# A change to a kernel

A Trainium2 kernel in Tile. Each change is traced through the code before it is run; then its result is given, and at the end why.

## The inputs

From the reference program:

~~~python
D_MODEL = 1024
BATCH = 1
SEQ = 256
DEPTH = 2
N_EVEN = (DEPTH + 1) // 2
N_ODD = DEPTH // 2
RMS_EPS = 1e-6
GDN_HEADS = 4
GDN_DK = 128
GDN_DV = 128
GDN_QK_W = GDN_HEADS * GDN_DK
GDN_V_W = GDN_HEADS * GDN_DV
GDN_CONV = 4
GDN_CHUNK = 64
POOL_WINDOWS = (2, 4, 8, 16)
POOL_GROUPS = len(POOL_WINDOWS)
POOL_GROUP_W = 128
POOL_W = POOL_GROUPS * POOL_GROUP_W
EVEN_QKV = 2 * GDN_QK_W + GDN_V_W
EVEN_IN = EVEN_QKV + GDN_V_W + 2 * GDN_HEADS + POOL_W
EVEN_OUT = GDN_V_W + POOL_W
DIL_PATTERNS = ((128, 1), (512, 4), (2048, 16))
ATT_GROUPS = len(DIL_PATTERNS)
ATT_HEADS = 8
ATT_DH = 128
ATT_W = ATT_HEADS * ATT_DH
ODD_IN = ATT_GROUPS * 3 * ATT_W
ATT_BLOCK = 128
D_FF = 2816
FFN_CONV = 3
GRID_W = 64
CTX_LEN = 256
Q_BLOCK = 128
EPS = 1e-6
ROPE_THETA = 10000.0
A_HEADS = 6
A_KV_HEADS = 2
A_GROUP = A_HEADS // A_KV_HEADS
A_HEAD_DIM = 128
A_Q_WIDTH = A_HEADS * A_HEAD_DIM
A_KV_WIDTH = A_KV_HEADS * A_HEAD_DIM
B_GROUPS = 4
B_GROUP_DIM = 64
C_HEADS = 8
C_QK_DIM = 64
def setup_inputs(seed=0):
    out = dict(first_inputs(seed))
    for name, value in second_inputs(seed + 1).items():
        if name != "x":
            out[name + "_2"] = value
    return out
def setup_inputs(seed=0):
    import zlib
    import numpy as np
    out = dict(_drawn_inputs(seed))
    spreads = {}
    factors = {'norm_mix': 4.188,
     'norm_ffn': 3.589,
     'gdn_norm': 7.6,
     'att_q_norm': 8.0,
     'att_k_norm': 8.0,
     'ffn_conv_b': 8.0,
     'c_lambda_q2_2': 8.0,
     'c_lambda_k2_2': 8.0,
     'b_ada_2': 3.149,
     'a_q_gain_2': 8.0,
     'a_k_gain_2': 8.0,
     'b_gain_2': 4.051,
     'w_group_2': 3.149,
     'b_group_2': 8.0,
     'w_router_2': 3.728,
     'b_router_2': 7.594,
     'w_gate_2': 2.824}
    for name, (base, spread) in spreads.items():
        noise = np.random.default_rng([zlib.crc32(name.encode()), seed]).standard_normal(out[name].shape)
        drawn = base * np.exp(spread * noise) if base else spread * noise
        out[name] = jnp.asarray(drawn.astype(out[name].dtype))
    for name, factor in factors.items():
        out[name] = (out[name] * factor).astype(out[name].dtype)
    return out
~~~

## The kernel

This version passes the check below. Parts that the changes do not touch are left out, as marked.

~~~python
import math
from contextlib import ExitStack
import numpy as np
import concourse.bass as bass
import concourse.tile as tile
from concourse import mybir
from concourse._compat import with_exitstack
F32 = mybir.dt.float32
F32R = mybir.dt.float32r
I32 = mybir.dt.int32
AF = mybir.ActivationFunctionType
ALU = mybir.AluOpType
# ... lines 13 to 15 left out
P = 128
D = 1024
KT = 8
T = 256
NE = 16
FENCE = 0
LATER = 200
MORE = 3
PARTS = 2
# ... lines 25 to 31 left out
def _vec_layout():
    cols, at = {}, 0
# ... lines 34 to 47 left out
def _layout(parts):
    out, at = {}, 0
# ... lines 50 to 53 left out
def _rope_consts(dim):
    rows, grid = T // 64, 64
    row = np.broadcast_to(np.arange(rows, dtype=np.float32)[:, None], (rows, grid)).reshape(-1)
    col = np.broadcast_to(np.arange(grid, dtype=np.float32)[None, :], (rows, grid)).reshape(-1)
    half = dim // 2
# ... lines 59 to 62 left out
    for s, pos in ((0, row), (1, col)):
        ang = (pos[:, None] * inv).astype(np.float32)
        for h in range(2):
            at = s * half + h * q
# ... lines 67 to 88 left out
        same = (i[:, None] // (2 * b)) == (i[None, :] // (2 * b))
# ... lines 90 to 176 left out
        for n, kt, nk, cw in (("w_gate_2", 4, 2, 512), ("w_up_2", 4, 2, 512), ("w_down_2", 2, 2, 1024)):
# ... lines 178 to 182 left out
def kernel_body(ctx: ExitStack, tc: tile.TileContext, a: dict, out: bass.AP, dbg: dict):
    nc = tc.nc
    s_, g_, t_ = nc.scalar, nc.gpsimd, nc.tensor
    class Fenced:
        def __init__(self, eng):
            self.eng, self.last, self.bb, self.left = eng, None, None, 0
        def __getattr__(self, name):
            f = getattr(self.eng, name)
            def call(*args, **kw):
                r = f(*args, **kw)
                if self.left and self.bb is nc.cur_bb:
                    self.left -= 1
                    tc.add_manual_dep(r.ins, self.last.name,
# ... lines 196 to 199 left out
        def fence(self, r, n):
            self.last, self.bb, self.left = r.ins, nc.cur_bb, n
    v_ = Fenced(nc.vector)
    q_ = Fenced(nc.sync)
    cp = ctx.enter_context(tc.tile_pool(name="cp", bufs=1))
    sm = ctx.enter_context(tc.tile_pool(name="sm", bufs=4))
    ps = ctx.enter_context(tc.tile_pool(name="ps", bufs=3, space=PSUM))
    dr = ctx.enter_context(tc.tile_pool(name="dr", bufs=1, space=DRAM))
    uid = [0]
    def nm(s):
        uid[0] += 1
        return f"{s}_{uid[0]}"
    def psum(tag="acc"):
        return ps.tile([P, 512], F32, tag=tag, name=nm(tag), bufs={"acc": 2, "sc": 2, "tr": 4}[tag])
# ... lines 214 to 221 left out
    C = {k: kb[:, s:e] for k, (s, e) in lay.items()}
    V = {k: vec[:, s:e] for k, (s, e) in VEC.items()}
    ident = C["ident"]
# ... lines 225 to 234 left out
    W = {"raw": ctx.enter_context(tc.tile_pool(name="wr", bufs=4)),
         "hi": ctx.enter_context(tc.tile_pool(name="wh", bufs=3))}
    ada_pool = ExitStack()
    W["ada0"] = ada_pool.enter_context(tc.tile_pool(name="ada_p", bufs=1, side="right"))
    turn = [0]
    def load_raw(src, pool="raw"):
        e = src.shape[-1]
        if pool == "raw" and MORE and "more" in W:
            turn[0] += 1
            pool = "more" if turn[0] % (4 + MORE) < MORE else "raw"
        raw = W[pool].tile([P, 2048], F32, tag="raw", name=nm("raw"))
        W["last"] = q_.dma_start(raw[:, :e], src)
        return raw, e
    def load_late(dst, src):
        r = nc.sync.dma_start(dst, src)
        tc.add_manual_dep(r.ins, W["last"].ins.name,
                          mybir.DependencyInfo(mybir.DependencyClass.NoSync, mybir.DependencyReason.DATA),
                          reason="in the order of use")
    def split(re, pool="hi"):
        raw, e = re
        hi = W[pool].tile([P, 2048], F32R, tag="hi", name=nm("hi"))
        lo = W[pool].tile([P, 2048], F32R, tag="lo", name=nm("lo"))
        for i in range(PARTS):
            sl = slice(i * e // PARTS, (i + 1) * e // PARTS)
            s_.copy(hi[:, sl], raw[:, sl])
            v_.tensor_tensor(lo[:, sl], raw[:, sl], hi[:, sl].bitcast(F32), op=ALU.subtract)
# ... lines 261 to 276 stand in the diff
            return r
    ws_ = Stream()
    fetch = ws_.get
    def split_small(pool, name, src, n):
        raw = pool.tile([P, n], F32, name=nm(name))
        load_late(raw, src)
        hi = pool.tile([P, n], F32R, name=nm(name + "h"))
        lo = pool.tile([P, n], F32R, name=nm(name + "l"))
        s_.copy(hi, raw)
        v_.tensor_tensor(lo, raw, hi.bitcast(F32), op=ALU.subtract)
        return hi, lo
    def mm3(o, lh, ll, rh, rl, first, last):
        t_.matmul(o, lh, rh, start=first, stop=False)
        t_.matmul(o, lh, rl, start=False, stop=False)
        t_.matmul(o, ll, rh, start=False, stop=last)
    def block_fm(o, wh, wl, b, cw, kt, xh, xl, k0=0, first=True, last=True,
                 order=None):
        wh3 = wh.rearrange("p (k c) -> p k c", c=cw)
        wl3 = wl.rearrange("p (k c) -> p k c", c=cw)
        for i, k in enumerate(order or range(kt)):
            mm3(o, wh3[:, k, b * P:(b + 1) * P], wl3[:, k, b * P:(b + 1) * P], xh[:, k0 + k, :], xl[:, k0 + k, :],
                first and i == 0, last and i == kt - 1)
    def bcast_cols(o, col):
        t_.transpose(o, col.to_broadcast([P, P]), ident)
# ... lines 301 to 305 left out
    class Ada:
        def __init__(self, src, bias, vecs, need):
            self.src, self.bias, self.vecs, self.need = src, bias, vecs, need
            self.mods = [cp.tile([P, 48], F32, name=nm("mods")) for _ in vecs]
            self.at = 0
            self.rows = None
            self.pending = []
        def make_rows(self):
            self.rows = [W[f"ada{i}"].tile([P, D], F32, tag=f"row{i}", name=nm("row")) for i in range(len(self.vecs))]
            for vec_, row in zip(self.vecs, self.rows):
                for k4 in range(0, KT, 4):
                    pt = psum("tr")
                    for k in range(4):
                        bcast_cols(pt[:, k * P:(k + 1) * P], vec_[:, k4 + k:k4 + k + 1])
                    s_.copy(row[:, k4 * P:(k4 + 4) * P], pt)
        def flush(self):
            for i, sl in self.pending:
                v_.tensor_tensor(self.mods[i][:, sl], self.mods[i][:, sl], self.bias[:, sl], op=ALU.add)
            self.pending = []
        def step(self):
            if self.at >= 24:
                self.flush()
                return False
            if self.rows is None:
                self.make_rows()
            raw = load_raw(self.src[self.at])[0].rearrange("p (b d) -> p b d", b=2)
            act = [i for i in range(len(self.vecs)) if self.at < self.need[i]]
            for b in range(2):
                m = 2 * self.at + b
                w = raw[:, b, :]
                for i in act:
                    col = self.mods[i][:, m:m + 1]
                    if i == 0:
                        o = w if len(act) == 1 else W["ada1"].tile([P, D], F32, tag="junk", name=nm("junk"))
# ... lines 340 to 357 left out
    def pump_until(i, at=24):
# ... lines 359 to 366 left out
        def add(self, g):
            self.gens.append(g)
# ... lines 369 to 379 left out
    side = Side()
    def mod(i, which, c):
        return adas[i].mods[which][:, c * 8:(c + 1) * 8]
    def one_plus(sc, gain=None):
# ... lines 384 to 395 left out
        v_.tensor_scalar(vv, src, scale, eps, op0=ALU.mult, op1=ALU.add)
# ... lines 397 to 399 left out
        v_.tensor_tensor(tt, y, y, op=ALU.mult)
        v_.tensor_tensor(tt, tt, hh, op=ALU.mult)
        v_.scalar_tensor_tensor(y, tt, 1.5, y, op0=ALU.add, op1=ALU.mult)
        v_.tensor_tensor(tt, y, y, op=ALU.mult)
        v_.tensor_tensor(tt, tt, vv, op=ALU.mult)
        v_.tensor_scalar(pp, tt, 0.375, -1.25, op0=ALU.mult, op1=ALU.add)
        v_.tensor_tensor(tt, tt, pp, op=ALU.mult)
# ... lines 407 to 409 left out
    nq = ctx.enter_context(tc.tile_pool(name="nq", bufs=3))
    class Norm:
        def __init__(self, x):
            self.x, self.st, self.row = x, psum("tr"), None
        def feed(self, k):
            sq = nq.tile([P, T], F32, tag="sq" if k % 2 else "ntmp", name=nm("sq"))
            s_.activation(sq, self.x[:, k, :], AF.Square)
            for tb in range(2):
                t_.matmul(self.st[:, tb:tb + 1], sq[:, tb * P:(tb + 1) * P], ones[:, 0:1], start=(k + tb == 0),
# ... lines 419 to 424 left out
        def finish(self):
            y = rsqrt(self.st[:, 0:2], 2, 1.0 / D, 1e-6)
# ... lines 427 to 435 left out
    def norm_mod(nrm, A, B, hh, hl):
        row = nrm.finish().row
        tmps = {}
        for k in range(KT + 1):
# ... lines 440 to 443 left out
            if k > 0:
                v_.scalar_tensor_tensor(hl[:, k - 1, :], tmps.pop(k - 1), B[:, k - 1:k], hh[:, k - 1, :].bitcast(F32),
                                        op0=ALU.add, op1=ALU.subtract)
    def hilo(hi, lo, src):
        s_.copy(hi, src)
        v_.tensor_tensor(lo, src, hi.bitcast(F32), op=ALU.subtract)
    def proj_add(cat_h, cat_l, streams, each=None, order=None):
        nt = cat_h.shape[-1]
        for j in range(4):
            wh, wl = fetch()
            for b in range(2):
                o = psum("sc" if b else "acc")
                block_fm(o[:, :nt], wh, wl, b, 256, KT, cat_h, cat_l, order=order)
# ... lines 457 to 463 left out
    ws_.add(*[a["ev_in"][j] for j in range(10)], *[a["ev_out"][j] for j in range(4)])
    def add_ffn(l):
        ws_.add(*[a[f"up{l}"][j] for j in range(22)], *[a[f"down{l}"][j] for j in range(16)])
    add_ffn(0)
    for h in range(8):
        ws_.add(*[a["od_qk"][3 * h + j] for j in range(3)], *[a["od_v"][2 * h + j] for j in range(2)])
    ws_.add(*[a["od_out"][j] for j in range(4)])
    add_ffn(1)
# ... lines 472 to 486 stand in the diff
    for what, j in O2:
        ws_.add(a["o2_" + what][j])
    ws_.add(*[a["o2_out"][j] for j in range(4)])
    add_moe(1, STATIC[1])
    def where(tag):
        print("ADA", tag, [q.at for q in adas])
    bst = ExitStack()
    bap = bst.enter_context(tc.tile_pool(name="bap", bufs=1, side="right"))
# ... lines 495 to 501 left out
    with ExitStack() as st:
        eo = st.enter_context(tc.tile_pool(name="eo", bufs=1))
# ... lines 504 to 507 left out
        ep = st3.enter_context(tc.tile_pool(name="ep", bufs=1))
# ... lines 509 to 520 left out
        def gates():
            o = psum("sc")
            for k in range(KT):
                mm3(o[:8, :T], bah[:, k * 8:(k + 1) * 8], bal[:, k * 8:(k + 1) * 8], hh[:, k, :], hl[:, k, :], k == 0,
# ... lines 525 to 527 left out
            pt = psum("tr")
            for tb in range(2):
                t_.transpose(pt[:, tb * 8:tb * 8 + 8], baF[:, tb * P:(tb + 1) * P], ident[:8, :8])
            yield
            ba = ep.tile([P, 2, 8], F32, name="ba")
            v_.tensor_copy(ba.rearrange("p a b -> p (a b)"), pt[:, :16])
            s_.activation(beta, ba[:, :, 0:4], AF.Exp, scale=-1.0)
# ... lines 535 to 538 left out
            s_.activation(sp, sp, AF.Exp, scale=-1.0)
# ... lines 540 to 548 left out
            pt = psum("tr")
# ... lines 550 to 574 left out
        def w2k(name, tag, bufs=1):
# ... lines 576 to 590 left out
        def gdn():
# ... lines 592 to 661 left out
            pt = tr4(lambda h: qkv[:, 4 + h, 0:P])
# ... lines 663 to 682 left out
            for h2 in range(0, 4, 2):
                ob = psum("tr")
# ... lines 685 to 692 left out
        for j in range(10):
            wh, wl = fetch()
# ... lines 695 to 733 left out
        pt = psum("tr")
# ... lines 735 to 740 left out
        for g in range(0, 4, 2):
# ... lines 742 to 744 left out
            for i in range(2):
                sc, oi = V["pool_scale"][:, g + i:g + i + 1], o[:, i * T:(i + 1) * T]
# ... lines 747 to 762 left out
    W["ada1"] = ada_pool.enter_context(tc.tile_pool(name="ada_q", bufs=1, side="right"))
    where("mix0")
    dump("x_mix0", xT.rearrange("p k t -> p (k t)"))
    def ffn(l, nrm, ups, downs, each=None):
        with ExitStack() as st:
            fp = st.enter_context(tc.tile_pool(name=f"fp{l}", bufs=1))
            ah = fp.tile([P, 22, T], F32R, name=f"f_ah{l}")
            al = fp.tile([P, 22, T], F32R, name=f"f_al{l}")
# ... lines 771 to 776 left out
            for j in range(22):
                wh, wl = fetch()
# ... lines 779 to 796 left out
                at = fp.tile([P, T], F32, tag="at", name=nm("at"), bufs=2)
# ... lines 798 to 802 left out
            for m in range(8):
                o = psum()
                for half in range(2):
                    wh, wl = fetch()
# ... lines 807 to 815 left out
    with ExitStack() as st:
        op_ = st.enter_context(tc.tile_pool(name="odp", bufs=1))
# ... lines 818 to 827 left out
        def attend(h, qk, vv, stp):
# ... lines 829 to 848 left out
            def soft(qb, sps):
                nk = (qb + 1) * P
                sc = op_.tile([P, 3, T], F32, tag="s_sc", name=nm("sc"), bufs=2)[:, :, :nk]
# ... lines 852 to 879 left out
            def store(qb, oT):
                sl = slice(qb * P, (qb + 1) * P)
# ... lines 882 to 898 left out
        for h in range(8):
# ... lines 900 to 902 left out
            for j in range(3):
                wh, wl = fetch()
# ... lines 905 to 917 left out
            for i in range(2):
                wh, wl = fetch()
                w3h = wh.rearrange("p (k c) -> p k c", c=384)
                w3l = wl.rearrange("p (k c) -> p k c", c=384)
                for tb in range(2):
                    for k in range(4):
                        kt = i * 4 + k
# ... lines 925 to 930 left out
            side.drain()
            side.add(attend(h, qk, vv, stp))
        side.drain()
# ... lines 934 to 940 left out
    hp = cst.enter_context(tc.tile_pool(name="e2x", bufs=1, side="right"))
# ... lines 942 to 948 left out
    with ExitStack() as st:
        qp = st.enter_context(tc.tile_pool(name="e2p", bufs=1))
        cat = qp.tile([P, KT, 2 * T], F32, name="q_cat")
        hp = cst.enter_context(tc.tile_pool(name="e2h", bufs=1, side="right"))
# ... lines 953 to 955 left out
        hp = st2.enter_context(tc.tile_pool(name="e2k", bufs=1))
# ... lines 957 to 964 left out
        def w2k(name):
            return hp.tile([P, 2 * T], F32, tag="w2k", name=nm(name), bufs=4)
# ... lines 967 to 971 left out
        def head_raw(o, gain, hg):
# ... lines 973 to 975 left out
            pt = psum("tr")
# ... lines 977 to 1038 left out
        def unit(h, hg, rq, blocks):
# ... lines 1040 to 1052 left out
            for i in range(n):
                s_.activation(pe[:, i * nk:(i + 1) * nk], sp_[:, i * nk:(i + 1) * nk], AF.Exp,
                              scale=rq[:, tb0 + i:tb0 + i + 1], bias=mx[:, i:i + 1], accum_out=ls[:, i:i + 1])
# ... lines 1056 to 1073 left out
        def tok_proj(evac):
            wh, wl = fetch()
            w3h = wh.rearrange("p (k c) -> p k c", c=256)
            w3l = wl.rearrange("p (k c) -> p k c", c=256)
            for tb in (2, 3, 0, 1):
                xh, xl = (hhc, hlc) if tb > 1 else (hhl, hll)
                o = psum()
                tsl = slice(tb % 2 * P, (tb % 2 + 1) * P)
                for kt in range(KT):
                    mm3(o[:, :256], xh[:, kt, tsl], xl[:, kt, tsl], w3h[:, kt, :], w3l[:, kt, :], kt == 0, kt == 7)
                evac(tb, o[:, :256])
                side.tick(2)
        side.width = 4
        wh, wl = fetch()
        for b in range(2):
            o = project(wh, wl, b)
            side.add(keys(b, o))
            side.tick()
        tok_proj(lambda tb, o: s_.copy(vt[:, tb, :], o))
        pump(E2P[0])
        for j in range(3):
            wh, wl = fetch()
            for b in range(2):
                o = project(wh, wl, b)
                side.tick(3)
                side.add(query(2 * j + b, o))
                side.tick(3)
            pump(E2P[1])
            if j == 1:
                tok_proj(lambda tb, o: s_.copy(gf[:, :, tb, :], o.rearrange("p (m c) -> p m c", m=2)))
                side.add(fourier())
                pump(E2P[2])
        cst.close()
        qp = cst.enter_context(tc.tile_pool(name="e2c", bufs=1, side="right"))
        cath = qp.tile([P, KT, 2 * T], F32R, name="q_cath")
        catl = qp.tile([P, KT, 2 * T], F32R, name="q_catl")
        side.drain()
        st2.close()
        order = (0, 1, 2, 3, 6, 7, 4, 5)
        for k in order:
            hilo(cath[:, k, :], catl[:, k, :], cat[:, k, :])
        nrmx, nrmc = Norm(xT), Norm(ctxT)
        pump_until(2, 12)
        proj_add(cath, catl, [(xT, mod(2, 0, 2), 0, nrmx), (ctxT, mod(2, 1, 2), T, nrmc)],
                 each=lambda j: pump(E2P[3]), order=order)
        cst.close()
# ... lines 1120 to 1122 left out
    ada_pool.close()
    dump("x_mix2", xT.rearrange("p k t -> p (k t)"))
    dump("c_mix2", ctxT.rearrange("p k t -> p (k t)"))
    def moe(l, streams):
        n_static = STATIC[l]
        nt = T * len(streams)
        TB = nt // P
        NT = TB * NE
        NV = 2 * TB - 1
        hrows = dr.tile([nt, D], F32, name=f"hrows{l}")
        yrows = dr.tile([2 * nt, D], F32, name=f"yrows{l}")
        more = ExitStack()
        if MORE:
            W["more"] = more.enter_context(tc.tile_pool(name=f"wm{l}", bufs=MORE, side="right"))
        ms = ExitStack()
        mp = ms.enter_context(tc.tile_pool(name=f"mp{l}", bufs=1))
        idx = mp.tile([P, 2, NE], I32, name=f"idx{l}")
        gate = mp.tile([P, NE], F32, name=f"gate{l}")
        oidx = mp.tile([P, 2, NV], I32, name=f"oidx{l}")
# ... lines 1142 to 1147 stand in the diff
        def gather(dst, col):
# ... lines 1149 to 1154 stand in the diff
            ra = ra_.enter_context(tc.tile_pool(name=f"ra{l}", bufs=1))
            rw = ra.tile([P, KT, 20], F32, name=f"rw{l}")
            nc.scalar.dma_start(rw.rearrange("p k c -> p (k c)"), a[f"router{l}"])
            lt = psum()
            h32s = []
            for nrm, A, B, g in streams:
                nrm.finish()
            for i, (nrm, A, B, g) in enumerate(streams):
                h32 = ra.tile([P, KT, T], F32, tag="h32", name=nm("h32"), bufs=len(streams))
                h32s.append(h32)
# ... lines 1165 to 1168 left out
            ls = ra.tile([20, nt], F32, name=f"ls{l}")
            s_.copy(ls, lt[:20, :nt])
            lp = psum()
            for b in range(TB):
                t_.transpose(lp[:, b * 20:(b + 1) * 20], ls[:, b * P:(b + 1) * P], ident[:20, :20])
            for b in range(TB):
                with tc.high_priority(offset=-LATER):
                    h32, tb = h32s[b // 2], b % 2
                    hr = ra.tile([P, D], F32, tag="hr", name=nm("hr"), bufs=TB)
                    for k4 in range(0, KT, 4):
                        tr = psum("sc" if k4 else "tr")
                        for k in range(k4, k4 + 4):
                            t_.transpose(tr[:, (k - k4) * P:(k - k4 + 1) * P], h32[:, k, tb * P:(tb + 1) * P], ident)
                        s_.copy(hr[:, k4 * P:(k4 + 4) * P], tr)
                    nc.scalar.dma_start(hrows[b * P:(b + 1) * P, :], hr)
            ra_.close()
# ... lines 1185 to 1193 left out
            for k in range(2):
                v_.tensor_scalar(wq[:, 0, k], C["tok"][:, :TB], -NONE, None, op0=ALU.add)
                v_.tensor_scalar(wq[:, 1, k], C["tok"][:, :TB], 2.0, k - NONE, op0=ALU.mult, op1=ALU.add)
            lg = t3("lg", 20)
            tt(lg, lp[:, :TB * 20].rearrange("p (a b) -> p a b", a=TB),
               V["rbias"][:, None, l * 20:(l + 1) * 20].to_broadcast([P, TB, 20]), ALU.add)
            def first_hot(vals, n, iota, m, oh):
                v_.tensor_reduce(m, vals, AX.X, ALU.max)
                eq = t3("eq", n)
                tt(eq, vals, ext(m, n), ALU.is_equal)
                io = iota[:, None, :].to_broadcast([P, TB, n])
# ... lines 1205 to 1207 left out
                tt(oh, io, ext(f, n), ALU.is_equal)
            gm, goh = t2("gm"), t3("goh", 4)
            first_hot(lg[:, :, 0:4], 4, C["iota4"], gm, goh)
# ... lines 1211 to 1215 left out
            oh2 = rp.tile([P, 2, TB, NE], F32, name=f"oh{l}")
            m1, m2 = t2("m1"), t2("m2")
            first_hot(em, 16, C["iota16"], m1, oh2[:, 0])
            em2 = t3("em2", 16)
            v_.scalar_tensor_tensor(em2, oh2[:, 0], -2.0 * BIG, em, op0=ALU.mult, op1=ALU.add)
            first_hot(em2, 16, C["iota16"], m2, oh2[:, 1])
# ... lines 1222 to 1224 left out
            NB = TB * NE
            As2 = As.rearrange("p a e -> p (a e)")
            t_.matmul(pre[:, :NB], C["striu"], As2, start=True, stop=True)
            t_.matmul(pre[:, NB:2 * NB], ones, As2, start=True, stop=True)
            ge = t3("ge", 4)
            tt(ge, lg[:, :, 0:4], ext(gm, 4), ALU.subtract)
            s_.activation(ge, ge, AF.Exp)
            w1, w2 = wq[:, 2, 0], wq[:, 2, 1]
            tt(w2, m2, m1, ALU.subtract)
# ... lines 1234 to 1242 left out
            qq = rp.tile([P, 2 * TB, 3, NE], F32, name=f"qq{l}")
            for i in range(3):
                tt(qq[:, :, i, :], ohs, ext(wqs[:, i], NE), ALU.mult)
            tot = pre[:, NB:2 * NB].rearrange("p (a e) -> p a e", a=TB)
            cu = rp.tile([P, TB + 1, NE], F32, name=f"cu{l}")
# ... lines 1248 to 1250 left out
            rank = t3("rank", NE)
            tt(rank, pre[:, :NB].rearrange("p (a e) -> p a e", a=TB), cu[:, :TB], ALU.add)
            tmp = rp.tile([P, 2, TB, NE], F32, name=f"tmp{l}")
            tt(tmp, oh2, rank[:, None].to_broadcast([P, 2, TB, NE]), ALU.mult)
            rk = rp.tile([P, 2 * TB], F32, name=f"rk{l}")
            v_.tensor_reduce(rk, tmp.rearrange("p k t e -> p (k t) e"), AX.X, ALU.add)
            def table(place, q, n):
                pk = rp.tile([P, 2 * TB, P], F32, tag="pk", name=nm("pk"))
                tt(pk, C["iota"][:, None, :].to_broadcast([P, 2 * TB, P]), ext(place, P), ALU.is_equal)
                pt = psum("sc")[:, :n]
                for i in range(2 * TB):
                    t_.matmul(pt, pk[:, i, :], q[:, i], start=(i == 0), stop=(i == 2 * TB - 1))
                return pt
# ... lines 1264 to 1271 stand in the diff
            v_.tensor_copy(novi, nov)
            v_.tensor_scalar(novi, novi, 7, None, op0=ALU.arith_shift_right)
            v_.tensor_copy(nov, novi)
            cum = nov
            for s in (1, 2, 4, 8):
                nx = rp.tile([P, NE], F32, name=nm("cum"))
                v_.tensor_copy(nx[:, :s], cum[:, :s])
                tt(nx[:, s:], cum[:, s:], cum[:, :NE - s], ALU.add)
                cum = nx
            v_.tensor_scalar(ntot, cum[:, NE - 1:NE], float(n_static), None, op0=ALU.max)
            pos = rp.tile([P, TB - 1, NE], F32, name=f"pos{l}")
            for c in range(1, TB):
                ok = rp.tile([P, NE], F32, name=nm("ok"))
                v_.tensor_scalar(ok, nov, float(c), 1000.0, op0=ALU.is_lt, op1=ALU.mult)
                tt(ok, ok, cum, ALU.add)
                tt(ok, ok, nov, ALU.subtract)
                v_.tensor_scalar(pos[:, c - 1, :], ok, float(c - 1), None, op0=ALU.add)
# ... lines 1289 to 1294 left out
            nov_n = (TB - 1) * NE
            sel = rp.tile([P, 2 * TB, TB - 1, NE], F32, name=f"sel{l}")
            for c in range(1, TB):
                oc = rp.tile([P, 2 * TB], F32, name=nm("oc"))
                v_.tensor_scalar(oc, ck, float(c), None, op0=ALU.is_equal)
                tt(sel[:, :, c - 1, :], ohs, ext(oc, NE), ALU.mult)
# ... lines 1301 to 1304 left out
            pt = table(rm, qo.rearrange("p a i n -> p a (i n)"), 3 * nov_n)
            tab = rp.tile([P, 4, nov_n], F32, name=f"tab{l}")
            v_.tensor_copy(tab[:, 0:3].rearrange("p a n -> p (a n)"), pt)
            v_.tensor_scalar(tab[:, 3].rearrange("p (c e) -> p c e", e=NE),
                             C["iota16"][:, None, :].to_broadcast([P, TB - 1, NE]), 16.0, None, op0=ALU.add)
            otab = rp.tile([P, 4, NV], F32, name=f"otab{l}")
            pos3 = pos.rearrange("p c e -> p (c e)")[:, None, :].to_broadcast([P, 4, nov_n])
            for j in range(NV):
                pick = rp.tile([P, 4, nov_n], F32, tag="pick", name=nm("pick"), bufs=2)
                v_.scalar_tensor_tensor(pick, pos3, float(j), tab, op0=ALU.is_equal, op1=ALU.mult)
                v_.tensor_reduce(otab[:, :, j], pick, AX.X, ALU.add)
            v_.tensor_scalar(oidx, otab[:, 0:2, :], NONE, None, op0=ALU.add)
            v_.tensor_copy(ogate, otab[:, 2, :])
            v_.tensor_copy(oexp, otab[:, 3, :])
        xs_ = ExitStack()
        wx = xs_.enter_context(tc.tile_pool(name=f"wx{l}", bufs=1))
        wo_ = ExitStack()
        wk = wo_.enter_context(tc.tile_pool(name=f"wk{l}", bufs=1, side="right"))
        def transpose_in(xg):
            xh = wx.tile([P, KT, P], F32R, tag="xh", name=nm("xh"), bufs=2)
            xl = wx.tile([P, KT, P], F32R, tag="xl", name=nm("xl"), bufs=2)
            for k4 in range(0, KT, 4):
                tr = psum("tr")
                for k in range(k4, k4 + 4):
                    t_.transpose(tr[:, (k - k4) * P:(k - k4 + 1) * P], xg[:, k * P:(k + 1) * P], ident)
                sl = slice(k4, k4 + 4)
                hilo(xh[:, sl, :].rearrange("p a b -> p (a b)"), xl[:, sl, :].rearrange("p a b -> p (a b)"), tr)
            return xh, xl
        def up_proj(xin, get):
            o = psum()
            for i in range(2):
                w = get()
                w3h = w[0].rearrange("p (k c) -> p k c", c=512)
                w3l = w[1].rearrange("p (k c) -> p k c", c=512)
                for k in range(4):
                    kt = 4 * i + k
                    mm3(o, xin[0][:, kt, :], xin[1][:, kt, :], w3h[:, k, :], w3l[:, k, :], kt == 0, kt == 7)
            return o
        def act_in(pg, pu):
            sg = wk.tile([P, 512], F32, tag="sg", name=nm("sg"), bufs=2)
            s_.activation(sg, pg, AF.Silu)
            v_.tensor_tensor(sg, pu, sg, op=ALU.mult)
            return sg
        def act_t(sg):
            tr = psum("tr")
            for k in range(4):
                t_.transpose(tr[:, k * P:(k + 1) * P], sg[:, k * P:(k + 1) * P], ident)
            ah = wk.tile([P, 4, P], F32R, tag="ah", name=nm("ah"), bufs=2)
# ... lines 1353 to 1360 stand in the diff
                w3h = w[0].rearrange("p (k c) -> p k c", c=1024)
                w3l = w[1].rearrange("p (k c) -> p k c", c=1024)
                for half in range(2):
                    c0 = half * 512
                    for k in range(2):
# ... lines 1366 to 1375 stand in the diff
        def late_src(j):
            regs = []
            def src(i):
                if not regs:
                    regs.append(nc.sync.value_load(oexp[0:1, j:j + 1], min_val=0, max_val=NE - 1))
                return dyn_src(regs[0])(i)
            return src
        tiles = [dict(g=idx[:, 0, e:e + 1], s=idx[:, 1, e:e + 1], w=gate[:, e:e + 1]) for e in range(NE)]
# ... lines 1384 to 1435 stand in the diff
        out_norms = []
# ... lines 1437 to 1453 stand in the diff
                      (nrmc, one_plus(mod(2, 1, 4)), mod(2, 1, 3), mod(2, 1, 5))])
# ... lines 1455 to 1464 stand in the diff
        norm_mod(nrmc, one_plus(mod(3, 1, 1)), mod(3, 1, 0), hh[:, :, T:], hl[:, :, T:])
        small = dp.tile([P, 6], F32, name="small")
        lam2, el, nlam, hg = small[:, 0:2], small[:, 2:4], small[:, 4:5], small[:, 5:6]
        lv = V["lam"].rearrange("p (a b) -> p a b", b=2)
        v_.tensor_tensor(lam2, lv[:, :, 0], lv[:, :, 1], op=ALU.mult)
        pt = psum("tr")
        t_.matmul(pt[:, 0:2], ones, lam2, start=True, stop=True)
        s_.activation(el, pt[:, 0:2], AF.Exp)
        v_.scalar_tensor_tensor(nlam, el[:, 1:2], LAM_INIT, el[:, 0:1], op0=ALU.subtract, op1=ALU.subtract)
        v_.tensor_scalar(hg, V["head_gain"], 1.0 - LAM_INIT, None, op0=ALU.mult)
        vt = dp.tile([P, 4, D], F32, name="o_v")
        qks = dp.tile([P, 8, 3 * T], F32, name="o_qk")
        done = [0] * 8
        turns = [0]
        def attend(h):
# ... lines 1480 to 1484 left out
            u = dp.tile([P, 2 * T], F32, tag="pe0", name=nm("ru"), bufs=3)
# ... lines 1486 to 1490 left out
            oS = dp.tile([P, 2, P], F32, tag="oS", name=nm("oS"), bufs=3)
            for qb in range(2):
                side.add(unit(h, qb, qk, oS))
        def unit(h, qb, qk, oS):
            while not ready[min(h // 2, 2)]:
# ... lines 1496 to 1498 left out
            for m in range(2):
                sp_ = psum(("sc", "tr")[turns[0] % 2])
                r0 = 64 * m
                t_.matmul(sp_, qk[r0:r0 + 64, qb * P:(qb + 1) * P], qk[r0:r0 + 64, T:], start=True, stop=True)
                sps.append(sp_)
# ... lines 1504 to 1506 left out
            pes = [dp.tile([P, 512], F32, tag=f"pe{m}", name=nm("pe"), bufs=3 - m) for m in range(2)]
# ... lines 1508 to 1510 left out
            for m in range(2):
                s_.activation(pes[m], sps[m], AF.Exp, scale=0.125, bias=mx[:, m:m + 1], accum_out=ls[:, m:m + 1])
# ... lines 1513 to 1518 left out
            for kb_ in range(4):
                t_.transpose(tr[:, kb_ * P:(kb_ + 1) * P], pes[0][:, kb_ * P:(kb_ + 1) * P], ident)
            pT = dp.tile([P, 4, P], F32, tag="pT3", name=nm("pT"), bufs=PT3)
            s_.copy(pT.rearrange("p a b -> p (a b)"), tr)
            yield
            while not ready[h // 2]:
# ... lines 1525 to 1529 left out
            done[h] += 1
            if done[h] == 2:
                side.add(finish(h, qk, oS))
        def finish(h, qk, oS):
            sq = dp.tile([P, 2, P], F32, tag="osq", name=nm("osq"), bufs=1)
# ... lines 1535 to 1546 left out
            for qb in range(2):
                v_.tensor_scalar(oS[:, qb, :], oS[:, qb, :], fin[:, qb:qb + 1], None, op0=ALU.mult)
                t_.transpose(o[:, qb * P:(qb + 1) * P], oS[:, qb, :], ident)
            s_.activation(qk[:, :T], o[:, :T], AF.Copy, scale=hg)
        side.width = 4
        ready = [False] * 4
        for what, j in O2:
            wh, wl = fetch()
            if what == "v":
                w3h = wh.rearrange("p (k c) -> p k c", c=256)
                w3l = wl.rearrange("p (k c) -> p k c", c=256)
                for tb in range(4):
                    o = psum()
                    tsl = slice(tb * P, (tb + 1) * P)
                    for kt in range(KT):
                        mm3(o[:, :256], hh[:, kt, tsl], hl[:, kt, tsl], w3h[:, kt, :], w3l[:, kt, :], kt == 0, kt == 7)
                    s_.copy(vt[:, tb, j * 256:(j + 1) * 256], o[:, :256])
                    side.tick(O2T[0])
                ready[j] = True
                continue
            for b in range(2):
                o = psum()
                if what == "q":
                    block_fm(o[:, :T], wh, wl, b, 256, KT, hh[:, :, :T], hl[:, :, :T])
                    s_.copy(qks[:, 2 * j + b, :T], o[:, :T])
                else:
                    block_fm(o, wh, wl, b, 256, KT, hh, hl)
                    s_.copy(qks[:, 2 * j + b, T:], o)
# ... lines 1575 to 1581 stand in the diff
        for h in range(8):
            hilo(cath[:, h, :], catl[:, h, :], qks[:, h, :T])
        nrm = Norm(xT)
        proj_add(cath, catl, [(xT, mod(3, 0, 2), 0, nrm)])
        hst.close()
    dump("x_mix3", xT.rearrange("p k t -> p (k t)"))
    nrm, = moe(1, [(nrm, one_plus(mod(3, 0, 4)), mod(3, 0, 3), mod(3, 0, 5))])
    row = nrm.finish().row
    for k in range(KT):
        v_.scalar_tensor_tensor(xT[:, k, :], xT[:, k, :], V["final"][:, k:k + 1], row[:, :T], op0=ALU.mult,
                                op1=ALU.mult)
# ... lines 1593 to 1598 stand in the diff
    import concourse.tile as _tile
    nc = _bacc.Bacc("TRN2", target_bir_lowering=False, num_devices=1)
    aps = {n: nc.dram_tensor(f"in_{n}_dram", v.shape, mybir.dt.from_np(v.dtype), kind="ExternalInput").ap()
           for n, v in arrays.items()}
    o = nc.dram_tensor("out_0_dram", (P, KT * T), F32, kind="ExternalOutput").ap()
    dbg = {n: nc.dram_tensor(n, s, F32, kind="ExternalOutput").ap() for n, s in (dbg_shapes or {}).items()}
    with _tile.TileContext(nc, schedule_with_timeline_sim=True) as tc:
        kernel_body(tc, aps, o, dbg)
    return nc
def kernel(**inputs):
# ... lines 1609 to 1613 left out
    return np.ascontiguousarray(y.transpose(2, 1, 0)).reshape(1, T, D)
~~~

## The check

Each version is built for the chip and then run in the instruction-level simulator with its race detector on. The run must end, and the outputs must be finite and agree with the reference within bounds. A version can fail by a data race, a semaphore race, a deadlock, NaN or inf, wrong values, a read of memory that it has not written, or a refusal by the build. The simulator fills memory that was never written with NaN and refuses most reads of bytes that still belong to an earlier tile. Tile gives a tile its slot at its first write; tiles of one tag take their slots in the order in which the code first writes them, while other ready work may be reordered; a deadlock over slots is found when the kernel is built.

## Change 1, to the kernel above

~~~diff
--- before.py
+++ after.py
@@ -261,16 +261,24 @@
         return hi[:, :e], lo[:, :e]
     class Stream:
         def __init__(self):
-            self.seq, self.done, self.at, self.ready, self.stops = [], 0, 0, {}, []
+            self.seq, self.done, self.at, self.loaded, self.ready, self.stops = [], 0, 0, {}, {}, []
         def add(self, *srcs):
             self.seq += srcs
         def stop(self):
             self.stops.append(len(self.seq))
+        def load(self, i):
+            if i not in self.loaded:
+                src = self.seq[i]
+                self.loaded[i] = load_raw(src() if callable(src) else src)
+            return self.loaded[i]
+        def preload(self, n):
+            for i in range(self.done, self.done + n):
+                self.load(i)
         def get(self):
             end = min([s + EXTRA for s in self.stops if s > self.at] + [len(self.seq)])
             while self.done < min(self.at + 3, end):
-                src = self.seq[self.done]
-                self.ready[self.done] = split(load_raw(src() if callable(src) else src))
+                self.load(self.done)
+                self.ready[self.done] = split(self.loaded.pop(self.done))
                 self.done += 1
             r = self.ready.pop(self.at)
             self.at += 1
@@ -472,15 +480,17 @@
     ws_.add(a["e2_qk"][0], a["e2_vf"][0], a["e2_qk"][1], a["e2_qk"][2], a["e2_vf"][1], a["e2_qk"][3],
             *[a["e2_out"][j] for j in range(4)])
     dyn = {}
+    def tile_order(n_static):
+        return [*range(NE - LATE), *range(NE, NE + n_static), *range(NE - LATE, NE)]
     def add_moe(l, n_static):
-        n = NE + n_static
         def src(j, i):
             return a[f"moe{l}"][j, i] if j < NE else (lambda: dyn[(l, j - NE)](i))
-        for j in range(n + 1):
-            if j < n:
+        order = tile_order(n_static)
+        for j, p in zip(order + [None], [None] + order):
+            if j is not None:
                 ws_.add(*[src(j, i) for i in range(4)])
-            if j > 0:
-                ws_.add(*[src(j - 1, i) for i in range(4, 6)])
+            if p is not None:
+                ws_.add(*[src(p, i) for i in range(4, 6)])
     STATIC = (3, 2)
     add_moe(0, STATIC[0])
     ws_.stop()
@@ -1142,6 +1152,7 @@
         ogate = mp.tile([P, NV], F32, name=f"ogate{l}")
         oexp = mp.tile([P, NV], I32, name=f"oexp{l}")
         ntot = mp.tile([P, 1], I32, name=f"ntot{l}")
+        ltok = mp.tile([P, LATE], F32, name=f"ltok{l}")
         xgs = [mp.tile([P, D], F32, name=f"xg{l}_{i}") for i in range(4)]
         for t in xgs:
             g_.memset(t, 0.0)
@@ -1149,6 +1160,9 @@
             g_.indirect_dma_start(out=dst, out_offset=None, in_=hrows,
                                   in_offset=bass.IndirectOffsetOnAxis(ap=col, axis=0), bounds_check=nt - 1,
                                   oob_is_err=False)
+        def scatter(src, col):
+            g_.indirect_dma_start(out=yrows, out_offset=bass.IndirectOffsetOnAxis(ap=col, axis=0), in_=src,
+                                  in_offset=None, bounds_check=2 * nt - 1, oob_is_err=False)
         with ExitStack() as rs:
             rp = rs.enter_context(tc.tile_pool(name=f"rp{l}", bufs=1, side="right"))
             ra_ = ExitStack()
@@ -1264,8 +1278,11 @@
             pt = table(rk, qq.rearrange("p a i e -> p a (i e)"), 3 * NE)
             v_.tensor_scalar(idx, pt[:, :2 * NE].rearrange("p (i e) -> p i e", i=2), NONE, None, op0=ALU.add)
             v_.tensor_copy(gate, pt[:, 2 * NE:])
+            v_.tensor_scalar(ltok, pt[:, NE - LATE:NE], NONE, None, op0=ALU.add)
             for j in range(3):
                 gather(xgs[j], idx[:, 0, j:j + 1])
+            for e in range(NE - LATE, NE):
+                scatter(xgs[3], idx[:, 1, e:e + 1])
             nov = rp.tile([P, NE], F32, name=f"nov{l}")
             novi = rp.tile([P, NE], I32, name=f"novi{l}")
             v_.tensor_scalar(nov, cu[:, TB], -1.0, 0.0, op0=ALU.add, op1=ALU.max)
@@ -1353,8 +1370,7 @@
             al = wk.tile([P, 4, P], F32R, tag="al", name=nm("al"), bufs=2)
             hilo(ah.rearrange("p a b -> p (a b)"), al.rearrange("p a b -> p (a b)"), tr)
             return ah, al
-        def down_proj(act, get, gcol, scol):
-            ob = wk.tile([P, D], F32, tag="ob", name=nm("ob"), bufs=2)
+        def down_proj(act, get, gcol):
             po = [psum("sc"), psum("sc")]
             for i in range(2):
                 w = get()
@@ -1366,10 +1382,27 @@
                         kt = 2 * i + k
                         mm3(po[half], act[0][:, kt, :], act[1][:, kt, :], w3h[:, k, c0:c0 + 512],
                             w3l[:, k, c0:c0 + 512], kt == 0, kt == 3)
+            return po
+        def out_rows(po, gcol, scol):
+            ob = wk.tile([P, D], F32R, tag="ob", name=nm("ob"), bufs=2).bitcast(F32)
             for half in range(2):
                 s_.activation(ob[:, half * 512:(half + 1) * 512], po[half], AF.Copy, scale=gcol)
-            g_.indirect_dma_start(out=yrows, out_offset=bass.IndirectOffsetOnAxis(ap=scol, axis=0), in_=ob,
-                                  in_offset=None, bounds_check=2 * nt - 1, oob_is_err=False)
+            scatter(ob, scol)
+        def out_late(po, gcol, e):
+            oh = wk.tile([P, D], F32R, tag="ob", name=nm("ob"), bufs=2)
+            ol = wk.tile([P, D], F32R, tag="ol", name=nm("ol"), bufs=2)
+            for half in range(2):
+                sl = slice(half * 512, (half + 1) * 512)
+                s_.activation(oh[:, sl], po[half], AF.Copy, scale=gcol)
+                v_.scalar_tensor_tensor(ol[:, sl], po[half], gcol, oh[:, sl].bitcast(F32), op0=ALU.mult,
+                                        op1=ALU.subtract)
+            return oh, ol
+        def place_late(i):
+            at = wk.tile([P, TB, P], F32R, tag="at", name=nm("at"), bufs=LATE)
+            for tb in range(TB):
+                v_.tensor_scalar(at[:, tb, :], C["iota"], float(tb * P), ltok[:, i:i + 1], op0=ALU.add,
+                                 op1=ALU.is_equal)
+            return at.rearrange("p a b -> p (a b)")
         wsrc = a[f"moe{l}"]
         def dyn_src(reg):
             return lambda i: wsrc[bass.ds(reg, 1), i].rearrange("o p f -> (o p) f")
@@ -1384,52 +1417,72 @@
         for j in range(n_static):
             tiles.append(dict(g=oidx[:, 0, j:j + 1], s=oidx[:, 1, j:j + 1], w=ogate[:, j:j + 1]))
             dyn[(l, j)] = late_src(j)
+        order = tile_order(n_static)
+        tiles = [tiles[j] for j in order]
         n = len(tiles)
         tiles[0]["xin"] = transpose_in(xgs[0])
+        def more_tiles():
+            n_t = nc.values_load(ntot[0:1, 0:1], min_val=n_static, max_val=NV)
+            with tc.For_i(n_static, n_t, 1) as c:
+                col = wk.tile([P, 2], I32, tag="col", name=nm("col"), bufs=1)
+                gcol = wk.tile([P, 1], F32, tag="gcol", name=nm("gcol"), bufs=1)
+                g_.tensor_copy(col[:, 0:1], oidx[:, 0, bass.ds(c, 1)])
+                g_.tensor_copy(col[:, 1:2], oidx[:, 1, bass.ds(c, 1)])
+                g_.tensor_copy(gcol, ogate[:, bass.ds(c, 1)])
+                src = dyn_src(nc.sync.value_load(oexp[0:1, bass.ds(c, 1)], min_val=0, max_val=NE - 1))
+                def part(i, c0):
+                    raw = wk.tile([P, 512], F32, tag="sg", name=nm("lraw"), bufs=2)
+                    nc.sync.dma_start(raw, src(i)[:, c0:c0 + 512])
+                    w = wk.tile([P, 2, 512], F32R, tag="ol", name=nm("lw"), bufs=2)
+                    hilo(w[:, 0, :], w[:, 1, :], raw)
+                    return w[:, 0, :], w[:, 1, :]
+                def up(i0):
+                    o = psum()
+                    for kt in range(KT):
+                        wh, wl = part(i0 + kt // 4, kt % 4 * 512)
+                        mm3(o, xin[0][:, kt, :], xin[1][:, kt, :], wh, wl, kt == 0, kt == 7)
+                    return o
+                gather(xgs[3], col[:, 0:1])
+                xin = transpose_in(xgs[3])
+                pg, pu = up(0), up(2)
+                ah, al = act_t(act_in(pg, pu))
+                po = [psum("sc"), psum("sc")]
+                for kt in range(4):
+                    for half in range(2):
+                        wh, wl = part(4 + kt // 2, kt % 2 * 1024 + half * 512)
+                        mm3(po[half], ah[:, kt, :], al[:, kt, :], wh, wl, kt == 0, kt == 3)
+                out_rows(po, gcol, col[:, 1:2])
+        late = []
         for j in range(n + 1):
             t = tiles[j] if j < n else None
             p = tiles[j - 1] if j > 0 else None
+            if j == LOOP_AT:
+                p["act"] = act_t(p["sg"])
+                ws_.preload(4 + MORE)
+                more_tiles()
             if t is not None:
                 pg = up_proj(t["xin"], fetch)
-            if p is not None:
+            if p is not None and j != LOOP_AT:
                 p["act"] = act_t(p["sg"])
             if t is not None:
                 pu = up_proj(t["xin"], fetch)
                 t["sg"] = act_in(pg, pu)
-                if j + 3 < n:
-                    gather(xgs[(j + 3) % 4], tiles[j + 3]["g"])
+                if 3 <= j + 2 < n:
+                    gather(xgs[(j + 2) % 4], tiles[j + 2]["g"])
                 if j + 1 < n:
                     tiles[j + 1]["xin"] = transpose_in(xgs[(j + 1) % 4])
             if p is not None:
-                down_proj(p["act"], fetch, p["w"], p["s"])
-        W.pop("more", None)
-        wo_.close()
-        more.close()
-        wk = xs_.enter_context(tc.tile_pool(name=f"wz{l}", bufs=1, side="right"))
-        W["loop"] = xs_.enter_context(tc.tile_pool(name=f"lp{l}", bufs=1))
-        n_t = nc.values_load(ntot[0:1, 0:1], min_val=n_static, max_val=NV)
-        with tc.For_i(n_static, n_t, 1) as c:
-            col = wk.tile([P, 2], I32, tag="col", name=nm("col"), bufs=1)
-            gcol = wk.tile([P, 1], F32, tag="gcol", name=nm("gcol"), bufs=1)
-            g_.tensor_copy(col[:, 0:1], oidx[:, 0, bass.ds(c, 1)])
-            g_.tensor_copy(col[:, 1:2], oidx[:, 1, bass.ds(c, 1)])
-            g_.tensor_copy(gcol, ogate[:, bass.ds(c, 1)])
-            src = dyn_src(nc.sync.value_load(oexp[0:1, bass.ds(c, 1)], min_val=0, max_val=NE - 1))
-            order = iter(range(6))
-            def get():
-                return split(load_raw(src(next(order)), "loop"), "loop")
-            gather(xgs[3], col[:, 0:1])
-            xin = transpose_in(xgs[3])
-            pg = up_proj(xin, get)
-            pu = up_proj(xin, get)
-            down_proj(act_t(act_in(pg, pu)), get, gcol, col[:, 1:2])
-        xs_.close()
-        wk = ms.enter_context(tc.tile_pool(name=f"yk{l}", bufs=1))
+                po = down_proj(p["act"], fetch, p["w"])
+                if j - 1 < n - LATE:
+                    out_rows(po, p["w"], p["s"])
+                else:
+                    i = j - 1 - (n - LATE)
+                    late.append((*out_late(po, p["w"], i), place_late(i)))
         yys = []
         for b in range(TB):
-            yys.append(wk.tile([P, 2, D], F32, name=nm("yy")))
-            r = nc.sync.dma_start(yys[b], yrows[2 * b * P:2 * (b + 1) * P, :].rearrange("(t k) d -> t k d", k=2))
-        q_.fence(r, 8)
+            yys.append(load_raw(yrows[2 * b * P:2 * (b + 1) * P, :].rearrange("(t k) d -> t (k d)", k=2))[0]
+                       .rearrange("p (k d) -> p k d", k=2))
+        q_.fence(W["last"], 8)
         for b in range(TB):
             eng = g_ if b > 1 else v_
             eng.tensor_tensor(yys[b][:, 0, :], yys[b][:, 0, :], yys[b][:, 1, :], op=ALU.add)
@@ -1437,17 +1490,33 @@
         for i, (nrm, A, B, g) in enumerate(streams):
             x = nrm.x
             new = Norm(x)
-            for k2 in range(0, KT, 2):
-                o = psum("sc" if k2 % 4 else "acc").rearrange("p (a b t) -> p a b t", a=2, b=2)
+            banks = [psum(("acc", "tr", "sc")[(k + i) // 2]).rearrange("p (k t) -> p k t", k=2) for k in range(4)]
+            for b, o in enumerate(banks):
                 for k in range(2):
+                    d = slice((2 * b + k) * P, (2 * b + k + 1) * P)
                     for tb in range(2):
-                        t_.transpose(o[:, k, tb, :], yys[2 * i + tb][:, 0, (k2 + k) * P:(k2 + k + 1) * P], ident)
+                        t_.matmul(o[:, k, tb * P:(tb + 1) * P], yys[2 * i + tb][:, 0, d], ident, start=(k + tb == 0),
+                                  stop=False)
+                    for oh, ol, at in late[:-1]:
+                        t_.matmul(o[:, k, :], oh[:, d], at[:, i * T:(i + 1) * T], start=False, stop=False)
+                        t_.matmul(o[:, k, :], ol[:, d], at[:, i * T:(i + 1) * T], start=False, stop=False)
+            oh, ol, at = late[-1]
+            for b, o in enumerate(banks):
                 for k in range(2):
-                    kk_ = k2 + k
-                    v_.scalar_tensor_tensor(x[:, kk_, :], o[:, k].rearrange("p b t -> p (b t)"), g[:, kk_:kk_ + 1],
-                                            x[:, kk_, :], op0=ALU.mult, op1=ALU.add)
+                    kk_ = 2 * b + k
+                    d = slice(kk_ * P, (kk_ + 1) * P)
+                    t_.matmul(o[:, k, :], oh[:, d], at[:, i * T:(i + 1) * T], start=False, stop=False)
+                    t_.matmul(o[:, k, :], ol[:, d], at[:, i * T:(i + 1) * T], start=False, stop=(k == 1))
+                for k in range(2):
+                    kk_ = 2 * b + k
+                    v_.scalar_tensor_tensor(x[:, kk_, :], o[:, k, :], g[:, kk_:kk_ + 1], x[:, kk_, :], op0=ALU.mult,
+                                            op1=ALU.add)
                     new.feed(kk_)
             out_norms.append(new)
+        W.pop("more", None)
+        wo_.close()
+        more.close()
+        xs_.close()
         ms.close()
         return out_norms
     nrmx, nrmc = moe(0, [(nrmx, one_plus(mod(2, 0, 4)), mod(2, 0, 3), mod(2, 0, 5)),
@@ -1455,10 +1524,10 @@
     dump("x_moe0", xT.rearrange("p k t -> p (k t)"))
     dump("c_moe0", ctxT.rearrange("p k t -> p (k t)"))
     with ExitStack() as st:
-        dp = st.enter_context(tc.tile_pool(name="o2k", bufs=1))
+        dp = st.enter_context(tc.tile_pool(name="o2k", bufs=1, side="right"))
         K = load_consts(dp, "k_odd", _OCONSTS)
         hst = ExitStack()
-        hp = hst.enter_context(tc.tile_pool(name="o2h", bufs=1, side="right"))
+        hp = hst.enter_context(tc.tile_pool(name="o2h", bufs=1))
         hh = hp.tile([P, KT, 2 * T], F32R, name="o_hh")
         hl = hp.tile([P, KT, 2 * T], F32R, name="o_hl")
         norm_mod(nrmx, one_plus(mod(3, 0, 1)), mod(3, 0, 0), hh[:, :, :T], hl[:, :, :T])
@@ -1575,7 +1644,7 @@
                     side.add(attend(2 * j + b))
                 side.tick(O2T[1])
         hst.close()
-        hp = hst.enter_context(tc.tile_pool(name="o2c", bufs=1, side="right"))
+        hp = hst.enter_context(tc.tile_pool(name="o2c", bufs=1))
         cath = hp.tile([P, KT, T], F32R, name="o_cath")
         catl = hp.tile([P, KT, T], F32R, name="o_catl")
         side.drain()
@@ -1593,6 +1662,8 @@
         if k % 2:
             nc.sync.dma_start(out[:, (k - 1) * T:(k + 1) * T], xT[:, k - 1:k + 1, :].rearrange("p k t -> p (k t)"))
 NONE = 4096.0
+LATE = 2
+LOOP_AT = 1
 GDN_SCALE = 128.0 ** -0.5
 def build(arrays, dbg_shapes=None):
     import concourse.bacc as _bacc
~~~

### Trace

1. Hunks in order.
 - `Stream`: `loaded`, `load`, `preload`; `get` splits from `loaded`. Tags raw, hi, lo.
 - `tile_order`/`add_moe`: the weight order puts the last two experts at the end.
 - `ltok` [P,2] F32 in `mp`.
 - `scatter` helper; zero scatters from `xgs[3]`.
 - `down_proj` returns two "sc" banks; `out_rows`, `out_late`, `place_late` use tags ob, ol, at in `wk`.
 - The run-time loop moves into `more_tiles`, called at j == 1; gathers run one step later; late tiles are collected.
 - `yys` come from `load_raw`; the combine becomes matmuls into four banks; pools close at the end.
 - `o2k` goes right, `o2h` and `o2c` go left.
 - `LATE = 2`, `LOOP_AT = 1`.

2. Weight order. For n_static 3 the order is 0..13, 16, 17, 18, 14, 15. `add_moe` adds t0 up (4 chunks), then t1 up (4), t0 down (2), and so on. Consumption at j=0 is 2+2 fetches; at j=1 it is 2+2 up and 2 down of t0. At j=19 only the two down chunks of t18 remain. `tiles = [tiles[j] for j in order]` applies the same permutation. The streams agree.

3. Preload. After j=0, `at` is 4 and `done` is 6 relative to the layer. `preload(7)` loads chunks 6..12, which belong to t1, t0 and t2, all static experts, so no `dyn` lambda is called early. Do seven raws fit? `turn % 7 < 3` gives three "more" and four "raw" in any seven consecutive turns, matching bufs 3 and 4. Chunks 0..5 were already split: chunk 5 needs the hi slot of chunk 2, whose matmuls precede it. Nothing in the loop calls `load_raw`. Later `get` finds chunk 6 in `loaded`, pops it and splits it, which frees its slot before chunk 13 is loaded. No slot cycle; `loaded` ends empty.

4. Tiles alive across the loop. `p["act"]` of tile 0 holds one of two ah/al slots, and the loop body takes the other. `tiles[1]["xin"]` holds one of two xh/xl slots; the loop's `xin` takes the other, because tile 0's has been read. `p["sg"]` was consumed by `act_t` before the loop, leaving both "sg" slots for `lraw` and the loop's own sg; that sg is first written after all up `lraw` tiles and read before the down ones. "ol" holds `lw` [P,2,512], the same 4 KiB as `ol`. In PSUM the body holds two "acc" (pg, pu), "tr" for transposes and two "sc". That fits bufs 2, 4, 2, as `pg` and `pu` of tile 0 are finished.

5. Loop indices. The up chunk view is "(k c)" with c=512, and `part(i0 + kt // 4, kt % 4 * 512)` for kt 0, 5, 7 gives (0,0), (1,512), (1,1536): right. Down has c=1024: kt=3, half=1 gives chunk 5, offset 1536: right. `xin` is a closure name assigned before `up(0)` runs.

6. Gather buffers. The first gathers fill xgs 0..2. The zero scatters read xgs[3], whose `memset(t, 0.0)` came earlier. The loop gathers into xgs[3]; then j=1 gathers tile 3 into xgs[3], and j=2 transposes it. At j=2 tile 4 goes to xgs[0], read before. At j=0 the guard `3 <= j + 2` skips. Rows out of bounds keep old finite data; their gate is 0 and their scatter index is 4096, beyond the bound.

7. Is every row of `yrows` written before the reads? Tokens in the first 128 of experts 0..13 go through `out_rows`. Those of 14 and 15 get zeros through `idx[:, 1, e:e + 1]`. Later ranks go through the static overflow tiles and the loop. Each (token, k) row has one writer. The `yys` load follows all of them, and Tile orders it by the DRAM tile's history. The rearrangement "(t k) d -> t (k d)" is 2048 wide and matches row 2·token+k.

8. Late placement. `ltok` is the table's first 16 columns (i=0) at 14 and 15, plus NONE, so it is the token number, or 4096 for an empty slot. `at` compares `C["iota"] + tb * P` with it. Slots are on partitions for both `oh` and `at`, so lhsT `oh[:, d]` times `at` gives [d, token]. Tile position 17 gives i=0, expert 14; position 18 gives i=1, expert 15. Tags ob, ol and at have two slots each for the two late tiles, and no later tile asks for them. Operands: `ol` has one PSUM tensor and one SBUF tensor, which the Trainium skill's PSUM page allows; the matmul operands are F32R written as F32R, and both yys and ident are F32.

9. Bank bits. Only (k=0, tb=0) has start. The PSUM page says that this clears the bits of the whole 2 KiB bank, and that a matmul without it overwrites where the bit is clear. So k=0 tb=1, and k=1 tb=0 and tb=1, overwrite their own disjoint columns, while the late matmuls, over 256 columns just written, add. Does the missing stop on k=0 matter? The same page says that on hardware `last_mm` has no effect.

10. Banks and slots. For i=0: acc, acc, tr, tr; for i=1: acc, tr, tr, sc. First writes on "tr": two banks, new norm 0, then i=1's two banks, then norm 1. Slot four takes the first bank of i=1; the next reuses a bank of i=0, whose `scalar_tensor_tensor` has run; norm 1 takes the other. Norm 0 keeps one. No wait leads back to itself. "sc" waits only for the last `out_late`.

11. `yys` in raw slots. Four are held until the combine. Could a prefetched chunk wait behind them? Chunks past the layer were loaded earlier in code, at most two beyond the last fetched one, and hi/lo have three slots. Their splits need only matmuls that need no `yys`. `W["last"]` for the fence is set after the loop, in the current block.

12. Pools. On the right `wm` opened before `wk`, and `wo_` closes before `more`; on the left `wx` closes before `ms`. `W.pop("more")` now comes after the last `load_raw`. The swap of `o2k` and `o2h` keeps last-in-first-out on each side, from the printed lines. `wk` grows by ol 8 KiB and at 4 KiB, with col and gcol small. The visible pools there come to about 174 KiB (raw 32, hi/lo 48, more 24, xgs 16, wk 32, wx 16, nq 6); `cp` is partly left out, so the total cannot be formed.

13. Weighing. Every value, slot and bank followed closes. The riskiest new access is the read of `yrows` rows belonging to late experts, closed by `scatter(xgs[3], idx[:, 1, e:e + 1])`; next is the seven raws held over the loop, closed by the 4+3 rotation. Residual doubt lies in space and in tiles crossing the run-time loop. The forecast is a pass.

Verdict before the run: it passes the check (chance of passing: 75 in 100).

### Result

The version passed the check.

## Why change 1 passed

A near version deadlocked:

~~~text
DeadlockException: Deadlock detected!
Tile raw_1951_13191 (needed by I-13192, InstDMACopy from kernel.py::192) is waiting for a slot of tag 'raw' of pool 'wm0' (bufs=3); all of that tag's slots are held by raw_1845_12690, raw_1846_12692, raw_1847_12694.
Tile lraw_1857_12760 (needed by I-12714, BassTileLoopBlock from kernel.py::1426) is waiting for a slot of tag 'sg' of pool 'wk0' (bufs=2); only 1 of that tag's slots is held (by sg_1838_12667), but this control-flow block can't start until as many are free as its body uses.
[cut]
~~~

From that version to this one:

~~~diff
--- before.py
+++ after.py
@@ -1458,9 +1458,10 @@
             p = tiles[j - 1] if j > 0 else None
             if j == LOOP_AT:
+                p["act"] = act_t(p["sg"])
                 ws_.preload(4 + MORE)
                 more_tiles()
             if t is not None:
                 pg = up_proj(t["xin"], fetch)
-            if p is not None:
+            if p is not None and j != LOOP_AT:
                 p["act"] = act_t(p["sg"])
             if t is not None:
~~~

The easiest place to break is slot tag `sg` at the run-time loop. The pool gives it `bufs=2`, and the loop body uses it both for `lraw` in `part` and for the silu tile in `act_in`. Before the loop, `act_in` at j=0 has left tile 0's `sg` in one slot. In this version `p["act"] = act_t(p["sg"])` stands before `ws_.preload(4 + MORE)` and `more_tiles()`, so its transposes release that slot first. `if p is not None and j != LOOP_AT:` stops a second call.

The near version called `act_t` for tile 0 only after the loop. Its message names the holder, `sg_1838_12667`, and states the deciding rule: the block "can't start until as many are free as its body uses". The release depended on an instruction coded after the block, the transposes of `act_t`, whose `tr` tile had to follow the body's `tr` tiles in the order of first writes, so neither could go first. The other entry is likely a consequence: `raw_1951_13191` waits for the three `wm0` slots held by `raw_1845_12690`, `raw_1846_12692` and `raw_1847_12694`, likely preloaded chunks whose splits also follow the loop.

After the move, the tiles held in tags that the body shares are one `ah`/`al` pair and one `xin` pair, each with `bufs=2`, and the body takes one more of each.

On a chip. No chip run of this version is shown, and a pass in the simulator leaves that open.

The trace in hindsight. The forecast was right. Step 4 decided it: "consumed by `act_t` before the loop, leaving both "sg" slots". It did not state the block rule, which comes from the message, and step 13 ranked the `yrows` rows and the seven raws above this risk. The recounts agree: chunks 6 to 12 are preloaded, raws split 3 and 4, `wk` comes to 32 KiB, the visible sum to 174 KiB. The pass settles the doubts of steps 12 and 13 for the build and the simulator: space, and tiles crossing the loop. Step 12 rested on a partly left-out `cp`, and step 7 on partly left-out overflow tables.

To carry over. When a run-time loop is moved among tiles still in use, check for each tag its body shares that as many slots are free before the block as the body takes, and that no release it needs is both coded after the block and held behind it, as here by the order of first writes.
